# A change to a kernel

A Trainium2 kernel in Tile for eight cores. Each change is traced through the code before it is run; then its result is given, and at the end why.

## The inputs

From the reference program:

~~~python
D_MODEL = 1024
BATCH = 1
SEQ = 256
DEPTH = 1
ATTN_HEADS = 8
ATTN_HEAD_DIM = 64
ATTN_WIDTH = ATTN_HEADS * ATTN_HEAD_DIM
MOBA_BLOCK = 256
MOBA_TOPK = 3
MOBA_Q_BLOCK = 64
REL_BUCKETS = 32
REL_MAX_DISTANCE = 128
DN_HEADS = 4
DN_HEAD_K = 128
DN_HEAD_V = 128
DN_QK_WIDTH = DN_HEADS * DN_HEAD_K
DN_V_WIDTH = DN_HEADS * DN_HEAD_V
DN_CONV_WIDTH = 4
DN_CONV_CH = 2 * DN_QK_WIDTH + DN_V_WIDTH
DN_CHUNK = 64
D_MIX = ATTN_WIDTH + DN_V_WIDTH
IN_COLS = 4 * ATTN_WIDTH + DN_CONV_CH + DN_V_WIDTH + 2 * DN_HEADS
EPS = 1e-6
kernel_name = "hymba_moba_gated_deltanet_layer"
_drawn_inputs = setup_float32
def setup_float32(seed: int = 0) -> dict:
    key = jax.random.key(0)
    ks = jax.random.split(key, 12)
    f32 = jnp.float32
    x = jax.random.normal(ks[0], (BATCH, SEQ, D_MODEL), f32)
    rel_bias = 0.5 * jax.random.normal(ks[1], (REL_BUCKETS, ATTN_HEADS), f32)
    norm_w = 1.0 + 0.02 * jax.random.normal(ks[2], (DEPTH, D_MODEL), f32)
    w_in = jax.random.normal(ks[3], (DEPTH, D_MODEL, IN_COLS), f32) * D_MODEL ** -0.5
    q_norm_w = 1.0 + 0.02 * jax.random.normal(ks[4], (DEPTH, ATTN_HEAD_DIM), f32)
    k_norm_w = 1.0 + 0.02 * jax.random.normal(ks[5], (DEPTH, ATTN_HEAD_DIM), f32)
    conv_w = jax.random.normal(ks[6], (DEPTH, DN_CONV_WIDTH, DN_CONV_CH), f32) * DN_CONV_WIDTH ** -0.5
    a_log = jnp.log(jax.random.uniform(ks[7], (DEPTH, DN_HEADS), f32, minval=1.0, maxval=16.0))
    dt = jnp.exp(jax.random.uniform(ks[8], (DEPTH, DN_HEADS), f32,
                                    minval=math.log(1e-3), maxval=math.log(1e-1)))
    dt_bias = dt + jnp.log(-jnp.expm1(-dt))
    dn_norm_w = 1.0 + 0.02 * jax.random.normal(ks[9], (DEPTH, DN_HEAD_V), f32)
    w_out = jax.random.normal(ks[10], (DEPTH, D_MIX, D_MODEL), f32) * D_MIX ** -0.5
    return {"x": x, "rel_bias": rel_bias, "norm_w": norm_w, "w_in": w_in,
            "q_norm_w": q_norm_w, "k_norm_w": k_norm_w, "conv_w": conv_w,
            "a_log": a_log, "dt_bias": dt_bias, "dn_norm_w": dn_norm_w, "w_out": w_out}
def setup_float32(seed=0):
    import zlib
    import numpy as np
    out = dict(_drawn_inputs(seed))
    spreads = {}
    factors = {'norm_w': 4.033, 'q_norm_w': 8.0, 'k_norm_w': 8.0, 'dn_norm_w': 19.623, 'rel_bias': 5.633}
    for name, (base, spread) in spreads.items():
        noise = np.random.default_rng([zlib.crc32(name.encode()), seed]).standard_normal(out[name].shape)
        drawn = base * np.exp(spread * noise) if base else spread * noise
        out[name] = __import__('jax').numpy.asarray(drawn.astype(out[name].dtype))
    for name, factor in factors.items():
        out[name] = (out[name] * factor).astype(out[name].dtype)
    return out
def setup_inputs():
    return {k: jnp.asarray(v).astype(jnp.bfloat16) for k, v in setup_float32(0).items()}
~~~

## The kernel

This version passes the check below. Lines that stand in the diff are not repeated here, as marked.

~~~python
import math
from contextlib import ExitStack
import ml_dtypes
import numpy as np
from concourse import bass, mybir
AF = mybir.ActivationFunctionType
ALU = mybir.AluOpType
BF = mybir.dt.bfloat16
F32 = mybir.dt.float32
def input_shard_spec():
    return {}
def _bucket_onehot():
    u = np.arange(384)
    n = np.maximum(255 - u, 0)
    nf = np.maximum(n, 1).astype(np.float32)
    large = 16 + (np.log(nf / np.float32(16)) / np.float32(math.log(8.0)) * np.float32(16)).astype(np.int32)
    b = np.where(n < 16, n, np.minimum(large, 31))
    oh = np.zeros((33, 384), np.float32)
    for c in range(384):
        oh[b[c] if c <= 255 else 32, c] = 1.0
    return oh
def kernel(tc, ins, outs):
    nc = tc.nc
    x, w_in, w_out = ins["x"], ins["w_in"], ins["w_out"]
    out = outs[0]
    ET = mybir.EngineType
    r = np.arange(128)
    jj, ii = r[:, None], r[None, :]
    same = (jj // 16) == (ii // 16)
    masks = -np.concatenate([(ii > jj) & same, (ii > jj) & ~same], axis=1).astype(np.float32)
    mk_d = nc.inline_tensor(masks.astype(ml_dtypes.bfloat16), "mk_const")
    oh_d = nc.inline_tensor(_bucket_onehot().astype(ml_dtypes.bfloat16), "oh_const")
    with ExitStack() as es:
        pool = es.enter_context(tc.sbuf_pool(name="sb", bufs=1))
        pp = es.enter_context(tc.psum_pool(name="ps", bufs=7))
        dp = es.enter_context(tc.tile_pool(name="dr", bufs=1, space=bass.MemoryType.DRAM))
        es.enter_context(tc.manual_schedule(engines={ET.PE, ET.DVE, ET.Activation, ET.Pool, ET.SP}))
        def sb(shape, dt, name):
            return pool.tile(shape, dt, name=name)
        def ps(name, dt=F32):
            return pp.tile([128, 512 if dt == F32 else 1024], dt, name=name, tag="bank")
        x_sb = sb([128, 2, 1024], BF, "x_sb")
        xv = x[0].rearrange("(t p) d -> p t d", p=128)
        wv = w_in[0].rearrange("(k p) c -> p k c", p=128)
        nc.sync.dma_start(out=x_sb[:, 0], in_=xv[:, 0])
        nw = sb([8, 128], BF, "nw")
# ... lines 47 to 56 stand in the diff
        nc.gpsimd.memset(ones[:], 1.0)
        ident = sb([128, 128], BF, "ident")
        nc.gpsimd.affine_select(
            out=ident[:], in_=ones[:], pattern=[[-1, 128]], compare_op=ALU.is_equal, fill=0.0, base=0, channel_multiplier=1
        )
        ident = ident[:]
        dps = pp.tile([128, 512], F32, name="dps", tag="dps", bufs=1)
        def warm(n, cols=512):
            for _ in range(n):
                nc.tensor.matmul(dps[:, 0:cols], dum[:, 0:128], dum[:, 0:cols], start=True, stop=True)
        warm(4)
        pid = nc.partition_id()
        h = pid % 4
        base = (pid // 4) * 2048 + h * 128
        w_sb = sb([128, 4, 8, 128], BF, "w_sb")
        def load_w(eng, j):
            eng.dma_start(out=w_sb[:, j], in_=wv[:, :, bass.ds(base + 512 * j, 128)])
        load_w(nc.scalar, 1)
        nc.scalar.preload_act_table(AF.Tanh)
        ones32 = sb([128, 128], F32, "ones32")
        nc.gpsimd.memset(ones32[:], 1.0)
        ident32 = sb([128, 128], F32, "ident32")
        nc.gpsimd.tensor_copy(ident32[:], ident)
        mhalf = sb([128, 8], F32, "mhalf")
        nc.gpsimd.memset(mhalf[:], -0.5)
        half = sb([128, 2], F32, "half")
        nc.gpsimd.memset(half[:], 0.5)
        relb = sb([33, 2], BF, "relb")
        nc.gpsimd.memset(relb[:], -1e30)
        vps = ps("vps", BF)
        nc.tensor.transpose(vps[:, 0:8], nw[:], ident[0:8, 0:8])
        cols = sb([128, 8], F32, "cols")
        nc.vector.tensor_copy(cols[:], vps[:, 0:8])
        ssx = [sb([128, 1], F32, f"ssx{t}") for t in range(2)]
        hT = sb([128, 8, 256], BF, "hT")
        rx = sb([128, 2], F32, "rx")
# ... lines 93 to 120 stand in the diff
        with tc.If(pid >= 4) as cmp:
            _deltanet(nc, tc, sb, ps, locals())
        with cmp.Else():
            _attention(nc, tc, sb, ps, dp, locals())
        nc.sync.dma_start(
            out=wo[:], in_=w_out[0].rearrange("(k p) c -> p k c", p=128)[:, :, bass.ds(pid * 128, 128)]
        )
        nc.sync.dma_start(out=xres[:], in_=xv[:, :, bass.ds(pid * 128, 128)])
        yg = [sb([128, 8, 128], BF, f"yg{t}") for t in range(2)]
        fin = [sb([128, 8, 128], BF, f"fin{t}") for t in range(2)]
        osl = [sb([128, 128], BF, f"osl{t}") for t in range(2)]
        shared = [t_[:] for t_ in yg + fin]
        with tc.collective(replica_groups=[list(range(8))], shared_outs=shared, sems=4) as cc:
            s = cc.sems
            for t in range(2):
                inc = cc.remote_dma_broadcast_einops(yg[t][:], yT[t][:], remote_sem=s[t], repeat="R p f -> S p R f")
            for t in range(2):
                cc.wait_inc(s[t], inc, acquire=[yg[t][:]])
                op = ps("op")
                for k in range(8):
                    nc.tensor.matmul(op[:, 0:128], yg[t][:, k], wo[:, k], start=(k == 0), stop=(k == 7))
                nc.vector.tensor_tensor(osl[t][:], op[:, 0:128], xres[:, t], ALU.add)
                cc.remote_dma_broadcast_einops(fin[t][:], osl[t][:], remote_sem=s[2 + t], repeat="R p f -> S p R f")
            for t in range(2):
                cc.wait_inc(s[2 + t], inc, acquire=[fin[t][:]])
                (nc.sync if t == 0 else nc.scalar).dma_start(
# ... lines 147 to 279 stand in the diff
    m16, moff = mk[:, 0], mk[:, 1]
    load_w(nc.sync, 0)
    load_w(nc.sync, 3)
    def mm(o, l, r_, start=True, stop=True):
        nc.tensor.matmul(o, l, r_, start=start, stop=stop)
    def evac(dst, src, b):
        if b == 0:
            nc.vector.tensor_copy(dst, src)
        else:
            nc.scalar.copy(dst, src)
    raws, cvs, s2 = {}, {}, {}
    def proj_mm(j, k):
        if k == 0:
            raws[j] = ps(f"rp{j}")
        mm(raws[j][:, 0:256], w_sb[:, j, k], hT[:, k], k == 0, k == 7)
    def conv_mm(j, t):
        if t == 0:
            cvs[j] = ps(f"cv{j}")
        mm(cvs[j][:, 0:256], diag[:, t * 3 + j], pads[j][:, t : t + 256], t == 0, t == 3)
    def tanh(j):
        th = sb([128, 256], F32, f"th{j}")
        nc.scalar.activation(th[:], cvs[j][:, 0:256], AF.Tanh, scale=0.5)
        return th
# ... lines 303 to 308 stand in the diff
            if queue:
                queue.pop(0)()
            else:
                warm(1, 256)
    def drain():
        while queue:
            queue.pop(0)()
    pads = {}
    for j in (1, 2, 0):
        pads[j] = sb([128, 260], BF, f"pad{j}")
# ... lines 319 to 394 stand in the diff
    for t in range(4):
        conv_mm(2, t)
    for t in range(4):
        nc.scalar.activation(diag[:, t * 3], ident, AF.Copy, scale=cc[:, t * 3 : t * 3 + 1])
    thv = tanh(2)
    for k in range(8):
        proj_mm(0, k)
    E0 = sb([128, 2, 128], F32, "E0")
    E1 = sb([128, 128], F32, "E1")
    nc.vector.tensor_tensor_scan(
        E0[:].rearrange("p a b -> p (a b)"),
        ab_p[:, 0:256],
        btd[:, 0:2].rearrange("p a b -> p (a b)"),
        0.0,
        ALU.mult,
        ALU.add,
    )
    Es = (E0[:, 0], E1[:], E0[:, 1])
    E16 = sb([128, 2, 128], F32, "E16")
    Eof = sb([128, 2, 128], F32, "Eof")
    nc.gpsimd.tensor_tensor(E16[:, 0], Es[0], m16, ALU.mult)
    sske = sb([128, 2], F32, "sske")
    nc.vector.tensor_scalar(sske[:], ssk[:, 0:2], 4e-6, None, ALU.add)
    nc.vector.tensor_tensor_scan(E1[:], ab_p[:, 128:256], btd[:, 2], 0.0, ALU.mult, ALU.add)
# ... lines 419 to 428 stand in the diff
    B = [sb([128, 128], BF, f"B{b}") for b in range(2)]
    C10 = sb([128, 128], BF, "C10")
# ... lines 431 to 440 stand in the diff
            p = ps(name + "p")
            n = 0
            if which in ("both", "n"):
                mm(p[:, n : n + 128], XT[b], X[b])
                n += 128
            if which in ("both", "t"):
                mm(p[:, n : n + 128], X[b], XT[b])
                n += 128
            s = sb([128, n], BF, f"{name}{b}")
            evac(s[:], p[:, 0:n], b)
            res.append(s)
        if which == "both":
            return [s[:, 0:128] for s in res], [s[:, 128:256] for s in res]
        return [s[:] for s in res]
    def grow(L, terms, name, b_eng=(0, 1)):
        res = []
        for b in range(2):
            p = ps(name + "p")
            n = len(terms[b])
            for i, t_ in enumerate(terms[b]):
                mm(p[:, 0:128], ident, t_, i == 0, False)
            for i, t_ in enumerate(terms[b]):
                mm(p[:, 0:128], L[b], t_, False, i == n - 1)
            s = sb([128, 128], BF, f"{name}{b}")
            evac(s[:], p[:, 0:128], b_eng[b])
# ... lines 466 to 498 stand in the diff
        nc.tensor.transpose(vt[:, t * 128 : t * 128 + 128], v2[:, t * 128 : t * 128 + 128], ident)
    fill(2)
    Nl, NTl = [], []
    for b in range(2):
        p = ps("np")
        mm(p[:, 0:128], YT[b], B[b][:])
        mm(p[:, 128:256], B[b][:], YT[b])
        s = sb([128, 256], BF, f"n{b}")
# ... lines 507 to 523 stand in the diff
    sqq = sb([128, 256], BF, "sqq")
# ... lines 525 to 564 stand in the diff
        oa, ob = ps(f"oa{t}"), ps(f"ob{t}")
        for o in (oa, ob):
# ... lines 567 to 573 stand in the diff
        os_ = sb([128, 128], BF, f"os{t}")
        nc.vector.tensor_copy(os_[:], ob[:, 0:128])
        lg = sb([128, 1], F32, f"lg{t}")
        nc.vector.tensor_scalar(lg[:], ms[t][:], 1.0 / 128, e2[:, t : t + 1], ALU.mult, ALU.add)
        rt = sb([128, 1], F32, f"rt{t}")
        nc.gpsimd.tensor_tensor(rt[:], lg[:], mhalf[:, 0:1], ALU.pow)
        rts.append((os_, rt))
        fill(3)
    for t, (os_, rt) in enumerate(rts):
        dg = sb([128, 128], BF, f"rdg{t}")
        nc.vector.tensor_scalar(dg[:], ident, rt[:], None, ALU.mult)
# ... lines 585 to 590 stand in the diff
~~~

## The check

Each version is built for the chip and then run in the instruction-level simulator with its race detector on. The run must end, and the outputs must be finite and agree with the reference within bounds. A version can fail by a data race, a semaphore race, a deadlock, NaN or inf, wrong values, a read of memory that it has not written, or a refusal by the build. The simulator fills memory that was never written with NaN and refuses most reads of bytes that still belong to an earlier tile. Tile gives a tile its slot at its first write; tiles of one tag take their slots in the order in which the code first writes them, while other ready work may be reordered; a deadlock over slots is found when the kernel is built. The race detector takes semaphore waits and drains, with what follows from them, as order. Queue order serves between TensorE's matmuls and transposes, except in the row-tile case below; on another engine it does not order a compute instruction's write after an earlier compute instruction's read, whatever the distance. It also counts as data races, when nothing orders them, two engines on one PSUM bank and 32-partition quadrant, reads included; two matmuls from different row tiles of one tiling mode into one bank and quadrant; and two Pool instructions in which different Q7 cores both read or both write the same 16 partitions, the cores being counted from each operand's start partition. A wait on an engine's compute instruction covers its earlier compute instructions. Most reads of SBUF or PSUM bytes last written under another tensor's name are refused, padding included.

## Change 1, to the kernel above

~~~diff
--- before.py
+++ after.py
@@ -47,10 +47,7 @@
         nc.sync.dma_start(out=nw[:], in_=ins["norm_w"][0].rearrange("(k p) -> k p", p=128))
         nc.sync.dma_start(out=x_sb[:, 1], in_=xv[:, 1])
         wba = sb([128, 8, 8], BF, "wba")
-        nc.sync.dma_start(out=wba[:], in_=wv[:, :, 4096:4104])
         ab = sb([1, 8], BF, "ab")
-        nc.sync.dma_start(out=ab[:, 0:4], in_=ins["a_log"][0:1, :])
-        nc.sync.dma_start(out=ab[:, 4:8], in_=ins["dt_bias"][0:1, :])
         dum = sb([128, 512], BF, "dum")
         nc.vector.memset(dum[:], 0.0)
         ones = sb([128, 128], BF, "ones")
@@ -93,28 +90,34 @@
         rxd = sb([128, 2, 128], F32, "rxd")
         rbc = sb([128, 256], F32, "rbc")
         for t in range(2):
-            tp = ps("tp", BF)
-            for k in range(8):
-                nc.tensor.transpose(tp[:, k * 128 : k * 128 + 128], x_sb[:, t, k * 128 : k * 128 + 128], ident)
-            warm(4, 256)
+            for g in range(2):
+                tp = ps("tp", BF)
+                for k in range(4):
+                    kk = g * 4 + k
+                    nc.tensor.transpose(tp[:, k * 128 : k * 128 + 128], x_sb[:, t, kk * 128 : kk * 128 + 128], ident)
+                nc.vector.tensor_tensor(
+                    hT[:, g * 4 : g * 4 + 4, t * 128 : t * 128 + 128],
+                    tp[:, 0:512].rearrange("p (a b) -> p a b", a=4),
+                    cols[:, g * 4 : g * 4 + 4].unsqueeze(2).to_broadcast([128, 4, 128]),
+                    ALU.mult,
+                )
             junk = sb([128, 1024], BF, f"junk{t}")
             nc.scalar.activation(junk[:], x_sb[:, t], AF.Square, accum_out=ssx[t][:])
             msx = sb([128, 1], F32, f"msx{t}")
             nc.gpsimd.tensor_scalar(msx[:], ssx[t][:], 1.0 / 1024, 1e-6, ALU.mult, ALU.add)
             nc.gpsimd.tensor_tensor(rx[:, t : t + 1], msx[:], mhalf[:, 0:1], ALU.pow)
-            nc.vector.tensor_tensor(
-                hT[:, :, t * 128 : t * 128 + 128],
-                tp[:].rearrange("p (a b) -> p a b", a=8),
-                cols[:].unsqueeze(2).to_broadcast([128, 8, 128]),
-                ALU.mult,
-            )
-        for t in range(2):
-            nc.vector.tensor_scalar(rxd[:, t], ident32[:], rx[:, t : t + 1], None, ALU.mult)
+        warm(3, 256)
+        def diag_r():
+            for t in range(2):
+                nc.vector.tensor_scalar(rxd[:, t], ident32[:], rx[:, t : t + 1], None, ALU.mult)
         def bcast_r():
             rbp = ps("rbp")
             for t in range(2):
                 nc.tensor.matmul(rbp[:, t * 128 : t * 128 + 128], ones32[:], rxd[:, t], start=True, stop=True)
-            nc.scalar.copy(rbc[:], rbp[:, 0:256])
+            rbps.append(rbp)
+        rbps = []
+        def rbc_copy():
+            nc.scalar.copy(rbc[:], rbps[-1][:, 0:256])
         yT = [sb([128, 128], BF, f"yT{t}") for t in range(2)]
         wo = sb([128, 8, 128], BF, "wo")
         xres = sb([128, 2, 128], BF, "xres")
@@ -147,133 +150,196 @@
                     out=out[0, t * 128 : t * 128 + 128, :], in_=fin[t][:].rearrange("p r c -> p (r c)")
                 )
 def _attention(nc, tc, sb, ps, dp, c):
-    w_sb, hT, rx, ident, yT, bcast_r, h, ins, oh_d, load_w = (
-        c[n] for n in ("w_sb", "hT", "rx", "ident", "yT", "bcast_r", "h", "ins", "oh_d", "load_w")
+    w_sb, hT, rx, ident, yT, bcast_r, diag_r, h, ins, oh_d, load_w, mhalf, relb, rbc, warm = (
+        c[n]
+        for n in (
+            "w_sb", "hT", "rx", "ident", "yT", "bcast_r", "diag_r", "h", "ins", "oh_d", "load_w", "mhalf", "relb",
+            "rbc", "warm",
+        )
     )
-    mhalf = c["mhalf"]
     load_w(nc.sync, 0)
-    load_w(nc.sync, 2)
-    relb = c["relb"]
     nc.sync.dma_start(out=relb[0:32, :], in_=ins["rel_bias"][:, bass.ds(h * 2, 2)])
     oh = sb([33, 384], BF, "oh")
     nc.sync.dma_start(out=oh[:], in_=oh_d[:, :])
+    load_w(nc.sync, 2)
     qkn = sb([2, 128], BF, "qkn")
-    for hh in range(2):
-        nc.sync.dma_start(out=qkn[0:1, hh * 64 : hh * 64 + 64], in_=ins["q_norm_w"][0:1, :])
-        nc.sync.dma_start(out=qkn[1:2, hh * 64 : hh * 64 + 64], in_=ins["k_norm_w"][0:1, :])
+    for i, n in enumerate(("q_norm_w", "k_norm_w")):
+        nc.sync.dma_start(
+            out=qkn[i : i + 1, :].rearrange("a (b d) -> a b d", b=2),
+            in_=ins[n][0:1, :].unsqueeze(1).to_broadcast([1, 2, 64]),
+        )
     load_w(nc.sync, 3)
-    bias = sb([128, 2, 256], BF, "bias")
+    qk = [sb([128, 256], BF, f"qk{t}") for t in range(2)]
+    v = [sb([128, 128], BF, f"v{t}") for t in range(2)]
+    sq = [sb([128, 256], F32, f"sq{t}") for t in range(2)]
+    ss = sb([128, 2, 4], F32, "ss")
+    ms = sb([128, 2, 4], F32, "ams")
+    rs = sb([128, 2, 4], F32, "ars")
+    rb = [sb([33, 128], BF, f"rb{hd}") for hd in range(2)]
     for hd in range(2):
-        rb = sb([33, 128], BF, f"rb{hd}")
-        nc.gpsimd.tensor_copy(rb[:], relb[:, hd : hd + 1].to_broadcast([33, 128]))
-        gp = ps("gp")
-        nc.tensor.matmul(gp[:, 0:384], rb[:], oh[:], start=True, stop=True)
-        gs = sb([128, 384], BF, f"gs{hd}")
-        nc.scalar.copy(gs[:], gp[:, 0:384])
-        scr = dp.tile([128 * 384], BF, name=f"scr{hd}")
-        nc.sync.dma_start(out=scr[:].rearrange("(p u) -> p u", u=384), in_=gs[:])
-        skew = scr[127 : 127 + 128 * 383].rearrange("(p u) -> p u", u=383)[:, 0:256]
-        nc.sync.dma_start(out=bias[:, hd], in_=skew)
-    qkv = sb([128, 2, 384], BF, "qkv")
-    sq = sb([128, 2, 256], F32, "sq")
-    ss = sb([128, 8], F32, "ss")
+        nc.gpsimd.tensor_copy(rb[hd][:], relb[:, hd : hd + 1].to_broadcast([33, 128]))
+    diag_r()
+    qkps = []
     for t in range(2):
         qp = ps("qp")
+        qkps.append(qp)
         for k in range(8):
             nc.tensor.matmul(
-                qp[:, 0:384].rearrange("p (j c) -> p j c", j=3),
+                qp[:, 0:256].rearrange("p (j c) -> p j c", j=2),
                 hT[:, k, t * 128 : t * 128 + 128],
-                w_sb[:, 0:3, k],
+                w_sb[:, 0:2, k],
                 start=(k == 0),
                 stop=(k == 7),
             )
-        nc.vector.tensor_scalar(qkv[:, t], qp[:, 0:384], rx[:, t : t + 1], None, ALU.mult)
-        nc.scalar.activation(sq[:, t], qkv[:, t, 0:256], AF.Square)
+    gps = []
+    for hd in range(2):
+        gp = ps("gp")
+        gps.append(gp)
+        nc.tensor.matmul(gp[:, 0:384], rb[hd][:], oh[:], start=True, stop=True)
+    for t in range(2):
+        nc.vector.tensor_scalar(qk[t][:], qkps[t][:, 0:256], rx[:, t : t + 1], None, ALU.mult)
+        nc.scalar.activation(sq[t][:], qk[t][:], AF.Square)
+    bias = [sb([128, 256], BF, f"bias{hd}") for hd in range(2)]
+    scrs = []
+    for hd in range(2):
+        gs = sb([128, 384], BF, f"gs{hd}")
+        nc.scalar.copy(gs[:], gps[hd][:, 0:384])
+        scr = dp.tile([128 * 384], BF, name=f"scr{hd}")
+        scrs.append(scr)
+        nc.sync.dma_start(out=scr[:].rearrange("(p u) -> p u", u=384), in_=gs[:])
+    for hd in range(2):
+        skew = scrs[hd][127 : 127 + 128 * 383].rearrange("(p u) -> p u", u=383)[:, 0:256]
+        nc.sync.dma_start(out=bias[hd][:], in_=skew)
+    for t in range(2):
         nc.vector.tensor_reduce(
-            ss[:, t * 4 : t * 4 + 4], sq[:, t].rearrange("p (a b) -> p a b", b=64), mybir.AxisListType.X, ALU.add
-        )
-    ms = sb([128, 8], F32, "ams")
-    nc.vector.tensor_scalar(ms[:], ss[:], 1.0 / 64, 1e-6, ALU.mult, ALU.add)
-    rs = sb([128, 8], F32, "ars")
-    nc.gpsimd.tensor_tensor(rs[:], ms[:], mhalf[:], ALU.pow)
+            ss[:, t], sq[t][:].rearrange("p (a b) -> p a b", b=64), mybir.AxisListType.X, ALU.add
+        )
+        nc.vector.tensor_scalar(ms[:, t], ss[:, t], 1.0 / 64, 1e-6, ALU.mult, ALU.add)
+        nc.gpsimd.tensor_tensor(rs[:, t], ms[:, t], mhalf[:, 0:4], ALU.pow)
+    bcast_r()
+    c["rbc_copy"]()
+    vp = [ps("vp0"), ps("vp1")]
+    for t in range(2):
+        for k in range(8):
+            nc.tensor.matmul(
+                vp[t][:, 0:128], hT[:, k, t * 128 : t * 128 + 128], w_sb[:, 2, k], start=(k == 0), stop=(k == 7)
+            )
+        nc.scalar.activation(v[t][:], vp[t][:, 0:128], AF.Copy, scale=rx[:, t : t + 1])
     qps = ps("qps", BF)
     nc.tensor.transpose(qps[:, 0:2], qkn[:], ident[0:2, 0:2])
     qkc = sb([128, 2], F32, "qkc")
     nc.vector.tensor_copy(qkc[:], qps[:, 0:2])
     wqk = sb([128, 1], F32, "wqk")
     nc.vector.tensor_scalar(wqk[:], qkc[:, 0:1], qkc[:, 1:2], 0.125, ALU.mult, ALU.mult)
-    qn = sb([128, 2, 256], BF, "qn")
-    qT = sb([128, 256], BF, "qT")
-    kT = sb([128, 256], BF, "kT")
-    tq = ps("tq", BF)
-    for t in range(2):
-        nc.vector.tensor_tensor(
-            qn[:, t].rearrange("p (a b) -> p a b", b=64),
-            qkv[:, t, 0:256].rearrange("p (a b) -> p a b", b=64),
-            rs[:, t * 4 : t * 4 + 4].unsqueeze(2).to_broadcast([128, 4, 64]),
-            ALU.mult,
-        )
-        nc.tensor.transpose(tq[:, t * 128 : t * 128 + 128], qn[:, t, 0:128], ident)
-        nc.tensor.transpose(tq[:, 256 + t * 128 : 256 + t * 128 + 128], qn[:, t, 128:256], ident)
-    nc.vector.tensor_scalar(qT[:], tq[:, 0:256], wqk[:], None, ALU.mult)
-    nc.scalar.copy(kT[:], tq[:, 256:512])
     zp = ps("azp")
     for k in range(8):
         nc.tensor.matmul(zp[:, 0:256], w_sb[:, 3, k], hT[:, k], start=(k == 0), stop=(k == 7))
-    bcast_r()
-    rbc = c["rbc"]
+    qT = sb([128, 256], BF, "qT")
+    kT = sb([128, 256], BF, "kT")
+    tq, tk = ps("tq", BF), ps("tk", BF)
+    for t in range(2):
+        ts = slice(t * 128, t * 128 + 128)
+        qn = sb([128, 256], BF, f"qn{t}")
+        nc.vector.tensor_tensor(
+            qn[:].rearrange("p (a b) -> p a b", b=64),
+            qk[t][:].rearrange("p (a b) -> p a b", b=64),
+            rs[:, t].unsqueeze(2).to_broadcast([128, 4, 64]),
+            ALU.mult,
+        )
+        nc.tensor.transpose(tq[:, ts], qn[:, 0:128], ident)
+        nc.tensor.transpose(tk[:, ts], qn[:, 128:256], ident)
+        warm(3, 256)
+    nc.vector.tensor_scalar(qT[:], tq[:, 0:256], wqk[:], None, ALU.mult)
+    nc.scalar.copy(kT[:], tk[:, 0:256])
     zr = sb([128, 256], F32, "zr")
     nc.vector.tensor_tensor(zr[:], zp[:, 0:256], rbc[:], ALU.mult)
     th = sb([128, 256], F32, "zth")
     nc.scalar.activation(th[:], zr[:], AF.Tanh, scale=0.5)
+    units = [(t, hd) for t in range(2) for hd in range(2)]
+    nm = [sb([128, 1], F32, f"nm{u}") for u in range(4)]
+    ls = [sb([128, 1], F32, f"ls{u}") for u in range(4)]
+    rl = [sb([128, 1], F32, f"rl{u}") for u in range(4)]
+    pt = [sb([128, 256], BF, f"p{u}") for u in range(4)]
+    dg = [sb([128, 128], BF, f"dg{u}") for u in range(4)]
+    pT = [sb([128, 256], BF, f"pT{u}") for u in range(4)]
+    sps = []
+    for t, hd in units:
+        hs = slice(hd * 64, hd * 64 + 64)
+        n = 128 * (t + 1)
+        sp = ps("sp")
+        sps.append(sp)
+        nc.tensor.matmul(sp[:, 0:n], ident, bias[hd][:, 256 - n : 256], start=True, stop=False)
+        nc.tensor.matmul(sp[:, 0:n], qT[hs, t * 128 : t * 128 + 128], kT[hs, 0:n], start=False, stop=True)
+    def s_max(u):
+        n = 128 * (units[u][0] + 1)
+        nc.vector.tensor_reduce(nm[u][:], sps[u][:, 0:n], mybir.AxisListType.X, ALU.max, negate=True)
+        nc.scalar.activation(pt[u][:, 0:n], sps[u][:, 0:n], AF.Exp, bias=nm[u][:], accum_out=ls[u][:])
+    ot = {}
     sz = sb([128, 256], F32, "sz")
+    def s_out(u):
+        t, hd = units[u]
+        n = 128 * (t + 1)
+        hs = slice(hd * 64, hd * 64 + 64)
+        nc.vector.reciprocal(rl[u][:], ls[u][:])
+        nc.vector.tensor_scalar(dg[u][:], ident, rl[u][:], None, ALU.mult)
+        ptp = ps("ptp")
+        for jt in range(t + 1):
+            js = slice(jt * 128, jt * 128 + 128)
+            nc.tensor.matmul(ptp[:, js], pt[u][:, js], dg[u][:], start=True, stop=True)
+        warm(3, 256)
+        if u % 2 == 0:
+            nc.vector.tensor_copy(pT[u][:, 0:n], ptp[:, 0:n])
+        else:
+            nc.scalar.copy(pT[u][:, 0:n], ptp[:, 0:n])
+    def s_val(u):
+        t, hd = units[u]
+        hs = slice(hd * 64, hd * 64 + 64)
+        if hd == 0:
+            ot[t] = ps("ot")
+        for jt in range(t + 1):
+            nc.tensor.matmul(
+                ot[t][hs, 0:128],
+                v[jt][:, hd * 64 : hd * 64 + 64],
+                pT[u][:, jt * 128 : jt * 128 + 128],
+                start=(jt == 0),
+                stop=(jt == t),
+            )
+        if hd == 1:
+            nc.vector.scalar_tensor_tensor(
+                yT[t][:], ot[t][:, 0:128], 0.5, sz[:, t * 128 : t * 128 + 128], ALU.mult, ALU.mult
+            )
+    s_max(0)
+    s_max(1)
     nc.vector.scalar_tensor_tensor(sz[:], th[:], 1.0, zr[:], ALU.add, ALU.mult)
-    nm = sb([128, 4], F32, "nm")
-    ls = sb([128, 4], F32, "ls")
-    rl = sb([128, 4], F32, "rl")
-    for hd in range(2):
-        hs = slice(hd * 64, hd * 64 + 64)
-        ptp = ps("ptp")
-        for t in range(2):
-            u = hd * 2 + t
-            n = 128 * (t + 1)
-            sp = ps("sp")
-            nc.tensor.matmul(sp[:, 0:n], qT[hs, t * 128 : t * 128 + 128], kT[hs, 0:n], start=True, stop=False)
-            nc.tensor.matmul(sp[:, 0:n], ident, bias[:, hd, 256 - n : 256], start=False, stop=True)
-            nc.vector.tensor_reduce(nm[:, u : u + 1], sp[:, 0:n], mybir.AxisListType.X, ALU.max, negate=True)
-            pt = sb([128, 256], BF, f"p{u}")
-            nc.scalar.activation(pt[:, 0:n], sp[:, 0:n], AF.Exp, bias=nm[:, u : u + 1], accum_out=ls[:, u : u + 1])
-            nc.vector.reciprocal(rl[:, u : u + 1], ls[:, u : u + 1])
-            dg = sb([128, 128], BF, f"dg{u}")
-            nc.vector.tensor_scalar(dg[:], ident, rl[:, u : u + 1], None, ALU.mult)
-            for jt in range(t + 1):
-                o = t * 128 if jt == 0 else 256
-                nc.tensor.matmul(ptp[:, o : o + 128], pt[:, jt * 128 : jt * 128 + 128], dg[:], start=True, stop=True)
-        pT = sb([128, 384], BF, f"pT{hd}")
-        nc.vector.tensor_copy(pT[:], ptp[:, 0:384])
-        ot = ps("ot")
-        nc.tensor.matmul(ot[hs, 0:256], qkv[:, 0, 256 + hd * 64 : 320 + hd * 64], pT[:, 0:256], start=True, stop=False)
-        nc.tensor.matmul(
-            ot[hs, 128:256], qkv[:, 1, 256 + hd * 64 : 320 + hd * 64], pT[:, 256:384], start=False, stop=True
-        )
-        for t in range(2):
-            cs = slice(t * 128, t * 128 + 128)
-            nc.vector.scalar_tensor_tensor(yT[t][hs, :], ot[hs, cs], 0.5, sz[hs, cs], ALU.mult, ALU.mult)
+    s_max(2)
+    s_out(0)
+    s_max(3)
+    s_out(1)
+    s_val(0)
+    s_out(2)
+    s_val(1)
+    s_out(3)
+    s_val(2)
+    s_val(3)
 def _deltanet(nc, tc, sb, ps, c):
-    w_sb, wba, hT, rx, ident, ident32, ones, ones32, ab, yT, bcast_r, h, ins, mk_d, load_w, rbc, warm, mhalf, half = (
+    w_sb, wba, hT, rx, ident, ident32, ones, ones32, ab, yT, bcast_r, h, ins, mk_d, load_w, rbc, warm, mhalf, half, diag_r, rbc_copy = (
         c[n]
         for n in (
             "w_sb", "wba", "hT", "rx", "ident", "ident32", "ones", "ones32", "ab", "yT", "bcast_r", "h", "ins",
-            "mk_d", "load_w", "rbc", "warm", "mhalf", "half",
+            "mk_d", "load_w", "rbc", "warm", "mhalf", "half", "diag_r", "rbc_copy",
         )
     )
     blocks = ((0, 0), (1, 1), (0, 1))
+    wv = c["wv"]
+    nc.sync.dma_start(out=wba[:], in_=wv[:, :, 4096:4104])
     vec = sb([13, 128], BF, "vec")
     nc.sync.dma_start(
         out=vec[0:12, :],
         in_=ins["conv_w"][0].rearrange("t (g c) -> (t g) c", c=512)[:, bass.ds(h * 128, 128)],
     )
     nc.sync.dma_start(out=vec[12:13, :], in_=ins["dn_norm_w"][0:1, :])
+    nc.sync.dma_start(out=ab[:, 0:4], in_=ins["a_log"][0:1, :])
+    nc.sync.dma_start(out=ab[:, 4:8], in_=ins["dt_bias"][0:1, :])
     load_w(nc.sync, 2)
     mk = sb([128, 2, 128], BF, "mk")
     nc.sync.dma_start(out=mk[:].rearrange("p a b -> p (a b)"), in_=mk_d[:, :])
@@ -303,6 +369,10 @@
     def silu(j, th):
         s2[j] = sb([128, 256], BF, f"s2{j}")
         nc.vector.scalar_tensor_tensor(s2[j][:], th[:], 1.0, cvs[j][:, 0:256], ALU.add, ALU.mult)
+    def pad_pool(j):
+        rs_ = sb([128, 256], F32, f"raw{j}")
+        nc.scalar.copy(rs_[:], raws[j][:, 0:256])
+        nc.gpsimd.tensor_tensor(pads[j][:, 3:259], rs_[:], rbc[:], ALU.mult)
     queue = []
     def fill(n):
         for _ in range(n):
@@ -319,76 +389,87 @@
         nc.gpsimd.memset(pads[j][:, 0:4], 0.0)
     btd = sb([128, 3, 128], F32, "btd")
     nc.gpsimd.memset(btd[:, 1], 0.0)
+    vps2 = ps("vps2", BF)
+    nc.tensor.transpose(vps2[:, 0:13], vec[:], ident[0:13, 0:13])
+    bap = ps("bap")
+    for t in range(2):
+        for k in range(8):
+            mm(bap[:, t * 8 : t * 8 + 8], hT[:, k, t * 128 : t * 128 + 128], wba[:, k], k == 0, k == 7)
     abp = ps("abp")
     mm(abp[:, 0:8], ones[0:1, :], ab[:])
+    cc = sb([128, 16], F32, "cc")
+    nc.vector.tensor_copy(cc[:, 0:13], vps2[:, 0:13])
+    diag = sb([128, 12, 128], BF, "diag")
+    def tap_dve(i):
+        nc.vector.tensor_scalar(diag[:, i], ident, cc[:, i : i + 1], None, ALU.mult)
+    tap_dve(1)
+    diag_r()
+    for k in range(4):
+        proj_mm(1, k)
+    bcast_r()
+    for k in range(4, 8):
+        proj_mm(1, k)
     par = sb([128, 2], F32, "par")
     nc.vector.tensor_copy(par[:], abp[:, bass.ds(h, 2, 4)])
     aneg = sb([128, 1], F32, "aneg")
     nc.scalar.activation(aneg[:], par[:, 0:1], AF.Exp)
-    bap = ps("bap")
-    for t in range(2):
-        for k in range(8):
-            mm(bap[:, t * 8 : t * 8 + 8], hT[:, k, t * 128 : t * 128 + 128], wba[:, k], k == 0, k == 7)
-    bcast_r()
-    for k in range(8):
-        proj_mm(1, k)
-    vps2 = ps("vps2", BF)
-    nc.tensor.transpose(vps2[:, 0:13], vec[:], ident[0:13, 0:13])
-    ba = sb([128, 2, 2], F32, "ba")
-    nc.vector.tensor_tensor(
-        ba[:],
-        bap[:, 0:16].rearrange("p (t c) -> p t c", t=2)[:, :, bass.ds(h, 2, 4)],
-        rx[:].unsqueeze(2).to_broadcast([128, 2, 2]),
-        ALU.mult,
-    )
-    nc.vector.tensor_scalar(aneg[:], aneg[:], -1.0, None, ALU.mult)
     ua = sb([128, 2], F32, "ua")
-    nc.vector.tensor_scalar(ua[:], ba[:, :, 1], par[:, 1:2], None, ALU.add)
-    cc = sb([128, 16], F32, "cc")
+    bb = sb([128, 2], F32, "bb")
+    for t in range(2):
+        nc.vector.tensor_scalar(
+            ua[:, t : t + 1], bap[:, bass.ds(h + (t * 8 + 4), 1)], rx[:, t : t + 1], par[:, 1:2], ALU.mult, ALU.add
+        )
+    for t in range(2):
+        nc.vector.tensor_scalar(
+            bb[:, t : t + 1], bap[:, bass.ds(h + t * 8, 1)], rx[:, t : t + 1], None, ALU.mult
+        )
     nab = sb([128, 2], F32, "nab")
     nc.vector.scalar_tensor_tensor(nab[:], ua[:], -1.0, ua[:], ALU.mult, ALU.min)
+    nc.vector.tensor_scalar(aneg[:], aneg[:], -1.0, None, ALU.mult)
+    tap_dve(4)
     amx = sb([128, 2], F32, "amx")
     nc.vector.tensor_scalar(amx[:], ua[:], 0.0, aneg[:], ALU.max, ALU.mult)
-    nc.vector.tensor_copy(cc[:, 0:13], vps2[:, 0:13])
+    tap_dve(7)
+    tap_dve(10)
     en = sb([128, 2], F32, "en")
     nc.scalar.activation(en[:], nab[:], AF.Exp)
     em = sb([128, 2], F32, "em")
     nc.scalar.activation(em[:], amx[:], AF.Exp)
     thb = sb([128, 2], F32, "thb")
-    nc.scalar.activation(thb[:], ba[:, :, 0], AF.Tanh, scale=0.5)
+    nc.scalar.activation(thb[:], bb[:], AF.Tanh, scale=0.5)
     nc.gpsimd.tensor_scalar(en[:], en[:], 1.0, None, ALU.add)
     al = sb([128, 2], F32, "al")
     nc.gpsimd.tensor_tensor(al[:], en[:], aneg[:].to_broadcast([128, 2]), ALU.pow)
     nc.gpsimd.tensor_tensor(al[:], al[:], em[:], ALU.mult)
-    diag = sb([128, 12, 128], BF, "diag")
-    for t in range(4):
-        nc.vector.tensor_scalar(diag[:, t * 3 + 1], ident, cc[:, t * 3 + 1 : t * 3 + 2], None, ALU.mult)
+    rbc_copy()
     nc.vector.tensor_tensor(pads[1][:, 3:259], raws[1][:, 0:256], rbc[:], ALU.mult)
     for t in range(4):
         nc.scalar.activation(diag[:, t * 3 + 2], ident, AF.Copy, scale=cc[:, t * 3 + 2 : t * 3 + 3])
+    for k in range(4):
+        proj_mm(2, k)
     for t in range(4):
         conv_mm(1, t)
     th = tanh(1)
-    for k in range(8):
+    for k in range(4, 8):
         proj_mm(2, k)
     beta = sb([128, 2], F32, "beta")
     nc.vector.tensor_scalar(beta[:], thb[:], 1.0, 0.5, ALU.add, ALU.mult)
+    ald = sb([128, 2, 128], F32, "ald")
+    for t in range(2):
+        nc.vector.tensor_scalar(ald[:, t], ident32[:], al[:, t : t + 1], None, ALU.mult)
+    for t in range(2):
+        nc.vector.tensor_scalar(btd[:, 2 * t], ident32[:], beta[:, t : t + 1], None, ALU.mult)
+    ab_p = ps("ab_p")
+    for t in range(2):
+        mm(ab_p[:, t * 128 : t * 128 + 128], ones32[:], ald[:, t])
     silu(1, th)
-    for t in range(2):
-        nc.vector.tensor_scalar(btd[:, 2 * t], ident32[:], beta[:, t : t + 1], None, ALU.mult)
-    ald = sb([128, 2, 128], F32, "ald")
-    for t in range(2):
-        nc.vector.tensor_scalar(ald[:, t], ident32[:], al[:, t : t + 1], None, ALU.mult)
     k2 = s2[1]
+    pad_pool(2)
     sqk = sb([128, 256], BF, "sqk")
     nc.scalar.activation(sqk[:], k2[:], AF.Square)
-    nc.vector.tensor_tensor(pads[2][:, 3:259], raws[2][:, 0:256], rbc[:], ALU.mult)
     kk = ps("kk")
     for b, (jt, it) in enumerate(blocks):
         mm(kk[:, b * 128 : b * 128 + 128], k2[:, jt * 128 : jt * 128 + 128], k2[:, it * 128 : it * 128 + 128])
-    ab_p = ps("ab_p")
-    for t in range(2):
-        mm(ab_p[:, t * 128 : t * 128 + 128], ones32[:], ald[:, t])
     ssk = ps("ssk")
     for t in range(2):
         mm(ssk[:, t : t + 1], sqk[:, t * 128 : t * 128 + 128], ones[:, 0:1])
@@ -419,10 +500,6 @@
     nc.gpsimd.tensor_tensor(E16[:, 1], Es[1], m16, ALU.mult)
     gam = sb([128, 2], F32, "gam")
     nc.vector.reciprocal(gam[:], sske[:])
-    for b in range(2):
-        nc.gpsimd.tensor_tensor(Eof[:, b], Es[b], moff, ALU.mult)
-    rinv = sb([128, 2], F32, "rinv")
-    nc.gpsimd.tensor_tensor(rinv[:], sske[:], half[:], ALU.pow)
     DT = [sb([128, 128], BF, f"DT{b}") for b in range(2)]
     D = [sb([128, 128], BF, f"D{b}") for b in range(2)]
     BT = [sb([128, 128], BF, f"BT{b}") for b in range(2)]
@@ -431,10 +508,23 @@
     kb = [kk[:, b * 128 : b * 128 + 128] for b in range(3)]
     for b in range(2):
         nc.vector.scalar_tensor_tensor(DT[b][:], kb[b], gam[:, b : b + 1], E16[:, b], ALU.mult, ALU.mult)
+    for b in range(2):
         tp = ps("dtp", BF)
         nc.tensor.transpose(tp[:, 0:128], DT[b][:], ident)
-        evac(D[b][:], tp[:, 0:128], b)
-        fill(2)
+        evac(D[b][:], tp[:, 0:128], 1 - b)
+        fill(1)
+    kg = sb([128, 3, 128], F32, "kg")
+    pad_pool(0)
+    for b, g in ((0, 0), (1, 1), (2, 0)):
+        nc.scalar.activation(kg[:, b], kb[b], AF.Copy, scale=gam[:, g : g + 1])
+    for b in range(2):
+        nc.gpsimd.tensor_tensor(Eof[:, b], Es[b], moff, ALU.mult)
+    for b in range(2):
+        nc.gpsimd.tensor_tensor(BT[b][:], kg[:, b], Eof[:, b], ALU.mult)
+    rinv = sb([128, 2], F32, "rinv")
+    nc.gpsimd.tensor_scalar(rinv[:], sske[:], 0.25, None, ALU.mult)
+    nc.gpsimd.tensor_tensor(rinv[:], rinv[:], half[:], ALU.pow)
+    nc.gpsimd.tensor_tensor(C10[:], kg[:, 2], Es[2], ALU.mult)
     def square(XT, X, name, which="both"):
         res = []
         for b in range(2):
@@ -466,33 +556,25 @@
             res.append(s[:])
         return res
     Dl, DTl = [d[:] for d in D], [d[:] for d in DT]
-    def pad_pool(j):
-        rs_ = sb([128, 256], F32, f"raw{j}")
-        nc.scalar.copy(rs_[:], raws[j][:, 0:256])
-        nc.gpsimd.tensor_tensor(pads[j][:, 3:259], rs_[:], rbc[:], ALU.mult)
     D2, D2T = square(DTl, Dl, "d2")
-    nc.vector.scalar_tensor_tensor(C10[:], kb[2], gam[:, 0:1], Es[2], ALU.mult, ALU.mult)
-    pad_pool(0)
+    silu(2, thv)
+    v2 = s2[2]
     fill(3)
     D4, D4T = square(D2T, D2, "d4")
     P2 = grow(D2, [[DTl[b], ident] for b in range(2)], "p2")
-    for b in range(2):
-        nc.vector.scalar_tensor_tensor(BT[b][:], kb[b], gam[:, b : b + 1], Eof[:, b], ALU.mult, ALU.mult)
+    fill(2)
+    D8 = square(D4T, D4, "d8", "n")
+    P3 = grow(D4, [[p] for p in P2], "p3")
     for t in range(4):
-        queue.append(lambda t=t: conv_mm(0, t))
-    D8 = square(D4T, D4, "d8", "n")
-    silu(2, thv)
-    v2 = s2[2]
-    P3 = grow(D4, [[p] for p in P2], "p3")
-    fill(4)
+        conv_mm(0, t)
     thq = tanh(0)
     for k in range(8):
         queue.append(lambda k=k: proj_mm(3, k))
     btp = [ps("btp0", BF), ps("btp1", BF)]
+    YT = grow(D8, [[p] for p in P3], "p4")
     for b in range(2):
         nc.tensor.transpose(btp[b][:, 0:128], BT[b][:], ident)
-        evac(B[b][:], btp[b][:, 0:128], b)
-    YT = grow(D8, [[p] for p in P3], "p4")
+        evac(B[b][:], btp[b][:, 0:128], 1 - b)
     vt = ps("vt", BF)
     V = sb([128, 2, 128], BF, "V")
     for t in range(2):
@@ -507,17 +589,17 @@
         evac(s[:], p[:, 0:256], b)
         Nl.append(s[:, 0:128])
         NTl.append(s[:, 128:256])
-    for t in range(2):
-        nc.vector.tensor_scalar(V[:, t], vt[:, t * 128 : t * 128 + 128], rinv[:, t : t + 1], 0.5, ALU.mult, ALU.mult)
     ytp = ps("ytp", BF)
     nc.tensor.transpose(ytp[:, 0:128], YT[1], ident)
     Y1 = sb([128, 128], BF, "Y1")
-    nc.scalar.copy(Y1[:], ytp[:, 0:128])
+    nc.vector.tensor_copy(Y1[:], ytp[:, 0:128])
+    for t in range(2):
+        nc.scalar.activation(V[:, t], vt[:, t * 128 : t * 128 + 128], AF.Copy, scale=rinv[:, t : t + 1])
     fill(2)
+    N2, N2T = square(NTl, Nl, "n2")
     z0p = ps("z0p")
     mm(z0p[:, 0:128], YT[0], V[:, 0])
     Z0 = sb([128, 128], BF, "Z0")
-    N2, N2T = square(NTl, Nl, "n2")
     nc.vector.tensor_copy(Z0[:], z0p[:, 0:128])
     silu(0, thq)
     q2 = s2[0]
@@ -525,40 +607,51 @@
     nc.scalar.activation(sqq[:], q2[:], AF.Square)
     cur = [Z0[:], Y1[:]]
     cur = grow(NTl, [[x_] for x_ in cur], "w0")
-    fill(2)
-    N4T = square(N2T, N2, "n4", "t")
-    cur = grow(N2T, [[x_] for x_ in cur], "w1")
-    qk = ps("qk")
-    PT = sb([128, 3, 128], BF, "PT")
-    for b, (jt, it) in enumerate(blocks):
-        mm(qk[:, b * 128 : b * 128 + 128], k2[:, jt * 128 : jt * 128 + 128], q2[:, it * 128 : it * 128 + 128])
-    ssq = ps("ssq")
-    for t in range(2):
-        mm(ssq[:, t : t + 1], sqq[:, t * 128 : t * 128 + 128], ones[:, 0:1])
     drain()
     zs = sb([128, 256], F32, "zs")
     thz = sb([128, 256], F32, "thz")
     sz = sb([128, 256], F32, "sz")
+    zraw = sb([128, 256], F32, "zraw")
+    N4T = square(N2T, N2, "n4", "t")
+    nc.scalar.copy(zraw[:], raws[3][:, 0:256])
+    nc.gpsimd.tensor_tensor(zs[:], zraw[:], rbc[:], ALU.mult)
+    qk = ps("qk")
+    PT = sb([128, 3, 128], BF, "PT")
+    pblocks = ((0, 0), (0, 1), (1, 1))
+    for b, (jt, it) in enumerate(pblocks):
+        mm(qk[:, b * 128 : b * 128 + 128], k2[:, jt * 128 : jt * 128 + 128], q2[:, it * 128 : it * 128 + 128])
+    ssq = ps("ssq")
+    for t in range(2):
+        mm(ssq[:, t : t + 1], sqq[:, t * 128 : t * 128 + 128], ones[:, 0:1])
+    cur = grow(N2T, [[x_] for x_ in cur], "w1")
+    nc.vector.scalar_tensor_tensor(PT[:, 2], qk[:, 256:384], gam[:, 1:2], E1[:], ALU.mult, ALU.mult)
+    fill(2)
     cur = grow(N4T, [[x_] for x_ in cur], "w2")
-    nc.vector.tensor_tensor(zs[:], raws[3][:, 0:256], rbc[:], ALU.mult)
-    for b, (jt, it) in enumerate(blocks):
-        nc.vector.scalar_tensor_tensor(
-            PT[:, b], qk[:, b * 128 : b * 128 + 128], gam[:, jt : jt + 1], Es[b], ALU.mult, ALU.mult
-        )
+    nc.vector.scalar_tensor_tensor(
+        PT[:, 0:2].rearrange("p a b -> p (a b)"),
+        qk[:, 0:256],
+        gam[:, 0:1],
+        E0[:].rearrange("p a b -> p (a b)"),
+        ALU.mult,
+        ALU.mult,
+    )
+    nc.scalar.activation(thz[:], zs[:], AF.Tanh, scale=0.5)
+    nc.gpsimd.tensor_tensor(sz[:], thz[:], zs[:], ALU.mult)
+    nc.gpsimd.tensor_tensor(sz[:], sz[:], zs[:], ALU.add)
+    W0, F1 = cur
+    fill(1)
+    rp_ = ps("r1p")
+    mm(rp_[:, 0:128], C10[:], W0)
+    hp = ps("hp")
+    mm(hp[:, 0:128], F1, PT[:, 2])
+    R1 = sb([128, 128], BF, "R1")
+    nc.vector.tensor_tensor(R1[:], V[:, 1], rp_[:, 0:128], ALU.subtract)
+    HT = sb([128, 128], BF, "HT")
+    nc.scalar.copy(HT[:], hp[:, 0:128])
     e2 = sb([128, 2], F32, "e2")
     nc.vector.tensor_scalar(e2[:], ssq[:, 0:2], 4e-6, 1.28e-4, ALU.add, ALU.mult)
-    nc.scalar.activation(thz[:], zs[:], AF.Tanh, scale=0.5)
-    W0, F1 = cur
-    hp = ps("hp")
-    rp_ = ps("r1p")
-    mm(rp_[:, 0:128], C10[:], W0)
-    mm(hp[:, 0:128], F1, PT[:, 1])
-    HT = sb([128, 128], BF, "HT")
-    nc.scalar.copy(HT[:], hp[:, 0:128])
-    R1 = sb([128, 128], BF, "R1")
-    nc.vector.tensor_tensor(R1[:], V[:, 1], rp_[:, 0:128], ALU.subtract)
-    nc.gpsimd.tensor_scalar(cc[:, 13:14], cc[:, 12:13], 0.5, None, ALU.mult)
-    nc.vector.scalar_tensor_tensor(sz[:], thz[:], 1.0, zs[:], ALU.add, ALU.mult)
+    dnw = sb([128, 1], F32, "dnw")
+    nc.vector.tensor_scalar(dnw[:], cc[:, 12:13], 0.5, None, ALU.mult)
     ms = [sb([128, 1], F32, f"ms{t}") for t in range(2)]
     rts = []
     for t in range(2):
@@ -567,7 +660,7 @@
             if t == 0:
                 mm(o[:, 0:128], PT[:, 0], W0)
             else:
-                mm(o[:, 0:128], PT[:, 2], W0, True, False)
+                mm(o[:, 0:128], PT[:, 1], W0, True, False)
                 mm(o[:, 0:128], HT[:], R1[:], False, True)
         sqj = sb([128, 128], F32, f"sqj{t}")
         nc.scalar.activation(sqj[:], oa[:, 0:128], AF.Square, accum_out=ms[t][:])
@@ -585,6 +678,6 @@
         yp = ps("yp")
         mm(yp[:, 0:128], os_[:], dg[:])
         nc.vector.scalar_tensor_tensor(
-            yT[t][:], yp[:, 0:128], cc[:, 13:14], sz[:, t * 128 : t * 128 + 128], ALU.mult, ALU.mult
+            yT[t][:], yp[:, 0:128], dnw[:], sz[:, t * 128 : t * 128 + 128], ALU.mult, ALU.mult
         )
         fill(4)
~~~

### Trace

1. Hunks in order.
 - Prologue: the DMAs into `wba` and `ab` leave the common code.
 - x transposes: `tp` goes from one tile per t to two, 4 transposes each, with two `hT` writes. `rxd` moves into `diag_r`. `rbc` moves from `bcast_r` into `rbc_copy` through list `rbps`.
 - Attention: rewritten, with per-t `qk`, `v`, `sq`, per-head `bias`, four units, and tag "bank" tiles `qp`, `gp`, `rbp`, `vp0`, `vp1`, `qps`, `azp`, `tq`, `tk`, `sp`, `ptp`, `ot`.
 - Deltanet: loads of `wba` and `ab`; `pad_pool` moved up; gates as `ua` and `bb`; `kg`, `rinv`, `BT`, `C10` on Act and Pool; `pblocks` for PT; `zraw`; `dnw`.

2. New names and moved reads. `wba` is written by `nc.sync.dma_start(out=wba[:]...)` before the `bap` matmuls, and `ab` by two DMAs before `abp`. Only deltanet reads either. `wv`, `diag_r` and `rbc_copy` are locals of `kernel` before `locals()` is taken. `rxd` is written by `diag_r()` before `bcast_r()` in each branch. Deltanet is traced first and appends its `rbp`; attention appends its own before `rbc_copy`, so `rbps[-1]` is the branch's own tile.

3. Prologue transposes. For g=0, `kk` is 0..3 into `tp[:, 0:512]`; for g=1 it is 4..7. The multiply writes `hT[:, 4:8]` with `cols[:, 4:8]`. The four (t, g) pairs cover all of `hT`, and only the 512 written columns of `tp` are read.

4. Attention bank count, limit 7. Can a first write wait on a reader traced later? `qp`×2 and `gp`×2 make 4 live; `qk` and `gs` free them. `rbp` is freed by `rbc_copy`. `vp0` and `vp1` are freed by the `v` copies, `qps` by `qkc`. `azp`, `tq`, `tk` make 3, freed by `zr`, `qT`, `kT`. Four `sp` make 4. Then `s_max(0..2)` free three before the first `ptp`; at `s_val(0)` only `ot` is live. The peak stays at or below 5, so no slot cycle.

5. Deltanet bank count. `vps2`, `bap`, `abp` make 3; the `cc` copy frees one; `rp1` and `rbp` make 4. The reads by `par`, `bb`, `rbc_copy` and `pads[1]` bring this to 0. Next come `rp2`, `cv1`, `ab_p`, then `kk`, `ssk` after `silu(1)` and `pad_pool(2)`. With `cv2` and `rp0` the live set is `ab_p`, `kk`, `ssk`, `cv2`, `rp0`: 5. `E0`, `sske`, `E1` release two, so `dtp` fits. `cv0` lives until `silu(0)`; beside it are `btp`×2, then `vt`, then `rp3` when `fill(2)` pops the first `proj_mm(3, 0)`, plus `np` and `ytp`: at most 5 or 6. Late, `ssq`, `r1p`, `hp` coexist. Under 7 throughout.

6. The sp accumulation. `ident` with `bias` starts over n columns (128 for t=0, 256 for t=1), then `qT[hs]` with K=64 accumulates. Is this a row-tile conflict? The first spans 128 rows and the second 64, so the modes differ, and each bank sees one head only. The old loop mixed the same two kinds in one bank with the reverse order. The two heads, the pair that would be two row tiles of one mode, use separate `sp` tiles.

7. Units. u=0: n=128, `pt[0][:, 0:128]`, one `ptp` block, `pT[0][:, 0:128]` written, and `s_val(0)` reads jt=0 only. u=2 (t=1, hd=0): n=256, two blocks, two accumulating matmuls with start at jt=0 and stop at jt=1. u=3 writes `ot[1][64:128]`: `first_mm` clears bits only in the quadrants written, as the PSUM page of the Trainium skill states, so head 0's rows survive. `yT` is written at hd==1, after `s_val` of both heads, and `sz` precedes `s_val(1)`. No unwritten column is read.

8. Bias round trip. `scr` is fully written, 49152 elements; the skew view covers 127 to 127+49024=49151. `gs0`, `gs1`, then the skews: each read depends on its own DRAM tile, and the tracked dependency makes the DMA wait. `qkn` rows take `[1, 2, 64]` from a zero-step source; a destination may not repeat elements, but this DRAM source may.

9. Gates. `par` holds columns h and h+4 of `abp`. `ua` reads `bap` column h+4 for t=0 and h+12 for t=1, at most 15, within the 16 written; `bb` reads h and h+8. Both scalars of `ua`, `rx` and `par`, are fp32, so they share one dtype, as the DVE rule asks. The values equal the old `ba` route.

10. Algebra. `rinv` becomes (0.25·sske)^0.5, half the old root, and `V` drops its 0.5. `kg` uses gam 0, 1, 0 for blocks (0,0), (1,1), (0,1), matching `gam[:, jt]`; `BT` multiplies by `Eof`, `C10` by `Es[2]`. PT: slots 0 and 1 use gam 0 with E0[0] and E0[1], slot 2 uses gam 1 with E1. Consumers changed alike: `PT[:, 2]` in `hp`, `PT[:, 1]` in the t=1 output. `sz` is thz·zs+zs, the old (thz+1)·zs. `dnw` replaces `cc[:, 13:14]`.

11. Pool operands: `kg`, `zraw`, `rs_`, `sske`, `Eof`, `thz` are all SBUF, each copied from PSUM by Act or computed there. All start at partition 0, so each Q7 core keeps its own partitions.

12. Two engines on one bank. `kk` is now read by DVE (`DT`) and by Act (`kg`). Does anything order `DT[1]` against `kg[:, 0]`? Act's earlier `evac(D[0])` implies only `DT[0]`. Reads against reads do collide in one bank and quadrant. However, the manual schedule fixes queue order only; semaphores are generated, and same-bank accesses of two engines within one tensor are serialized, reads included. `vt` moves wholly to Act, and `qk` stays on DVE.

13. Convolution. `pads[2]` and `pads[0]` are written by `pad_pool` over 3:259 after the memset of 0:4; `conv_mm` reads up to column 259. `pad_pool(2)` follows all of `proj_mm(2, 4..7)` and `rbc_copy`. Diagonals 1, 4, 7, 10 come from `tap_dve`, the rest from Act copies. The interleaved `proj_mm(2)` and `conv_mm(1)` use different banks.

14. Weighing: the index changes agree on both sides, banks stay under seven, and every moved load precedes its reader. The riskiest new access is the Act read of `kk` beside DVE's `DT[1]`, closed by the bank-level serialization that applies to `kk[:, b * 128 : b * 128 + 128]`. Smaller doubt: the broadcast DMA source. The forecast is a pass.

Verdict before the run: it passes the check (chance of passing: 84 in 100).

### Result

The version passed the check.

## Why change 1 passed

A near version read memory that it had not written, or went out of bounds:

~~~text
concourse.bass_interp.WorkerFailure: Worker process crashed during simulation: 5 (exit code 1), 6 (exit code 1), 7 (exit code 1), 8 (exit code 1)
Worker 5 raised RuntimeError: Attempt to read data for sbuf tensor rxd_150 (id: 24) accessed memory that's uninitialized
(The other workers' errors are in this exception's `raised`, and on stderr.)
~~~

From that version to this one:

~~~diff
--- before.py
+++ after.py
@@ -398,9 +398,4 @@
     abp = ps("abp")
     mm(abp[:, 0:8], ones[0:1, :], ab[:])
-    for k in range(4):
-        proj_mm(1, k)
-    bcast_r()
-    for k in range(4, 8):
-        proj_mm(1, k)
     cc = sb([128, 16], F32, "cc")
     nc.vector.tensor_copy(cc[:, 0:13], vps2[:, 0:13])
@@ -410,4 +405,9 @@
     tap_dve(1)
     diag_r()
+    for k in range(4):
+        proj_mm(1, k)
+    bcast_r()
+    for k in range(4, 8):
+        proj_mm(1, k)
     par = sb([128, 2], F32, "par")
     nc.vector.tensor_copy(par[:], abp[:, bass.ds(h, 2, 4)])
~~~

`rxd` is where the near version broke. Before it, common code wrote `rxd` and both branches then called `bcast_r()`. Now `diag_r()` holds the only write, and each branch must call it ahead of `bcast_r()`, whose matmuls read `rxd[:, t]`. Tile tracks dependencies as instructions are traced, so a read traced ahead of the first write has no producer to wait for.

In `_deltanet` the order is `tap_dve(1)`, `diag_r()`, `proj_mm(1, k)` for k 0 to 3, `bcast_r()`. In `_attention`, `diag_r()` precedes the `qp` matmuls and `bcast_r()` comes much later. Each `rxd[:, t]` half is therefore written before it is read.

The near version put the same `proj_mm(1, k)` and `bcast_r()` lines right after `mm(abp[:, 0:8], ones[0:1, :], ab[:])`, ahead of `diag_r()`. Its message names `rxd_150` as uninitialized, which is what that order produces. The message names only the tensor; the one printed reader of `rxd` is the `ones32` matmul in `bcast_r`. Four workers crashed, which matches the four cores with `pid >= 4`; attention's order is the same in both versions. The deciding rule, no read of unwritten memory, is the check's; the order comes from the code.

The trace in hindsight. Step 2 decided it: "`rxd` is written by `diag_r()` before `bcast_r()` in each branch", exactly the order the near version lacked in `_deltanet`. Step 14 nevertheless ranked the Act read of `kk` as riskiest, a place the near run does not touch.

One step has a wrong number. Step 13 says "`conv_mm` reads up to column 259"; with t = 3 the slice is 3:259, so the last column read is 258. Column 259 is never written, and reading it would have failed.

The pass settles, for the simulator only, the `kk` reads by DVE and Act and the broadcast source of `qkn`, and, by the build, the absence of a slot deadlock, though not the exact bank counts of steps 4 and 5. On a chip: not run.

To carry over. When a shared write is moved into a helper that each branch must call, check in every branch that the helper is traced before the first reader of its tile, here `diag_r()` before `bcast_r()`.
